# A change to a kernel

A Trainium2 kernel in raw Bass. Each change is traced through the code before it is run; then its result is given, and at the end why.

## The inputs

From the reference program:

~~~python
D_MODEL = 1024
BATCH = 1
SEQ = 256
DEPTH = 2
GRID_W = 64
CTX_LEN = 256
N_MIXERS = 3
N_HEADS = 16
N_KV_HEADS = 4
HEAD_DIM = D_MODEL // N_HEADS
Q_PER_KV = N_HEADS // N_KV_HEADS
QKV_DIM = (N_HEADS + 2 * N_KV_HEADS) * HEAD_DIM
ATTN_SCALE = HEAD_DIM ** -0.5
ROPE_THETA = 10000.0
BLOCK_Q = 128
WINDOW = 128
NA_WIN_H = 8
NA_WIN_W = 16
N_GROUPS = 4
EXPERTS_PER_GROUP = 8
N_EXPERTS = N_GROUPS * EXPERTS_PER_GROUP
TOP_K_IN_GROUP = 2
EXPERT_HIDDEN = D_MODEL // 2
MOE_BLOCK = 128
NORM_EPS = 1e-6
NEG_INF = -1e30
N_A_LAYERS = (DEPTH + N_MIXERS - 1) // N_MIXERS
N_B_LAYERS = (DEPTH + N_MIXERS - 2) // N_MIXERS
N_C_LAYERS = DEPTH // N_MIXERS
CHUNK = 64
BRANCH_W = 512
N_BRANCH = 3
EPS = 1e-6
SG_BLOCK = 128
SG_GROUPS = 4
SG_GROUP_W = BRANCH_W // SG_GROUPS
MLA_HEADS = 8
MLA_NOPE = 64
MLA_ROPE = 32
MLA_QK = MLA_NOPE + MLA_ROPE
MLA_V = 64
MLA_Q_RANK = 256
MLA_KV_RANK = 128
Q_BLOCK = 128
GLA_HEADS = 4
GLA_DK = 64
GLA_DV = 128
GLA_GATE_RANK = 16
GLA_TAU = 16.0
def setup_inputs(seed=0):
    out = dict(first_inputs(seed))
    for name, value in second_inputs(seed + 1).items():
        if name != "x":
            out[name + "_2"] = value
    return out
def setup_inputs(seed=0):
    import zlib
    import numpy as np
    out = dict(_drawn_inputs(seed))
    spreads = {}
    factors = {'g_attn': 5.827,
     'sink_a': 8.0,
     'gq_b': 8.0,
     'gk_b': 8.0,
     'b_group': 7.531,
     'b_router': 4.623,
     'sg_ln_g_2': 8.0,
     'sg_ln_b_2': 8.0,
     'sg_b_2': 8.0,
     'mla_cq_g_2': 8.0,
     'mla_ckv_g_2': 8.0,
     'mla_q_g_2': 8.0,
     'mla_k_g_2': 8.0,
     'gla_b_gate_2': 2.77,
     'gla_o_g_2': 6.323}
    for name, (base, spread) in spreads.items():
        noise = np.random.default_rng([zlib.crc32(name.encode()), seed]).standard_normal(out[name].shape)
        drawn = base * np.exp(spread * noise) if base else spread * noise
        out[name] = __import__('jax').numpy.asarray(drawn.astype(out[name].dtype))
    for name, factor in factors.items():
        out[name] = (out[name] * factor).astype(out[name].dtype)
    return out
~~~

## The kernel

This version passes the check below. Parts that the changes do not touch are left out, as marked.

~~~python
from contextlib import ExitStack
import concourse.bass as bass
from concourse import mybir
F32 = mybir.dt.float32
I32 = mybir.dt.int32
BF16 = mybir.dt.bfloat16
ALU = mybir.AluOpType
ACT = mybir.ActivationFunctionType
AX = mybir.AxisListType.X
P = 128
D = 1024
KD = D // P
NT = 4
LAT = 2
HEADS, KV, HD = 16, 4, 64
QKV_COLS = (HEADS + 2 * KV) * HD
GROUPS, EXPERTS = 4, 32
PER_GROUP = EXPERTS // GROUPS
HID = D // 2
EPS = 1e-6
NEG = -1e30
TOKENS = (NT * P, LAT * P)
# ... lines 23 to 25 left out
NB = [block_count(t) for t in TOKENS]
NBMAX = max(NB)
BW = 512
MH, MN, MR, MV = 8, 64, 32, 64
MQK = MN + MR
# ... lines 31 to 57 left out
SLOTS = 6
# ... lines 59 to 61 left out
    def due(sem, n=1):
        taken[sem.name] = (taken[sem.name] if sem.name in taken else 0) + n
        return taken[sem.name]
    def one(sem):
        given[sem.name] = so_far(sem) + 1
        return 1
    def so_far(sem):
        return given[sem.name] if sem.name in given else 0
    return due, one, so_far
def build(nc, t, out):
    ctx = ExitStack()
    with ctx:
        def sb(name, shape, dt=F32):
            return ctx.enter_context(nc.sbuf_tensor(name, shape, dt))
        def sem(name):
# ... lines 77 to 83 stand in the diff
        xc = sb("xc", [P, LAT, D])
# ... lines 85 to 92 stand in the diff
        def C(name):
            a, n = CONSTS[name]
            return cst[:, a:a + n]
        def cut(a, n, *dims, parts=P):
            v = big[0:parts, a:a + n]
            if len(dims) == 2:
                return v.rearrange("p (a b) -> p a b", a=dims[0])
            if len(dims) == 3:
                return v.rearrange("p (a b c) -> p a b c", a=dims[0], b=dims[1])
            return v
        def X(tile):
            return xl[:, tile, :] if tile < LAT else xc[:, tile - LAT, :]
        HT = cut(0, 4096, KD, NT * P)
        QP = cut(0, 2048, HEADS, P, parts=HD)
        QRt = cut(2048, 2048, HEADS, P, parts=HD)
        ROWS = cut(4096, 6144, NT, QKV_COLS)
        ADA = cut(4096, 6144, parts=2)
        SCR = 10240
        Hb = [cut(SCR + D * i, D) for i in range(2)]
        RP = cut(SCR, 1280, 20, HD)
        RPT = cut(SCR + 1280, 1280, 20, HD)
        KRt = cut(12800, 1024, KV, 2 * P, parts=HD)
        KPt = cut(13824, 1024, KV, 2 * P, parts=HD)
        PR = cut(14848, 1024, 2, 512)
# ... lines 117 to 122 stand in the diff
        XE = [cut(0 + D * i, D) for i in range(2)]
        XT = [cut(2048 + D * i, D, KD, P) for i in range(2)]
        SG = [cut(4096 + HID * i, HID) for i in range(2)]
        AC = [cut(5120 + HID * i, HID) for i in range(2)]
        AT = [cut(6144 + HID * i, HID, 4, P) for i in range(2)]
        YS = [cut(7168 + D * i, D) for i in range(2)]
        R0 = 12800
        def rt(n, *dims):
            nonlocal R0
            R0 += n
            return cut(R0 - n, n, *dims)
# ... lines 134 to 137 left out
        CNT, NBE, CA, CB = rt(32), rt(32), rt(32), rt(32)
        DST = rt(8, NT, 2)
        BIX, RIX = rt(8, NT, 2), rt(8, NT, 2)
        CMP = rt(8 * NBMAX, 8, NBMAX)
        OHR = rt(8 * P, 8, P)
        OHB = rt(8 * NBMAX, 8, NBMAX)
        assert R0 <= 16896
        BE = cut(0, NBMAX * 32, NBMAX, 32)
        BEF = cut(1408, NBMAX)
# ... lines 147 to 159 left out
        QK, SQ = rt(2 * MH * MQK, 2 * MH, MQK), rt(2 * MH * MQK, 2 * MH, MQK)
# ... lines 161 to 165 left out
        KMT = xc[0:MQK, :, :].rearrange("p t d -> p (t d)").rearrange("p (h n) -> p h n", h=MH)
        QMT = [PROJ[0:MQK, i, C_V:C_V + D].rearrange("p (h n) -> p h n", h=MH) for i in range(LAT)]
# ... lines 168 to 189 left out
        tm = [col(4) for _ in range(6)]
        hss, hrs = col(32), col(32)
        cosr, sinr, ra, rb = (col(32).rearrange("p (t c) -> p t c", t=LAT) for _ in range(4))
        posf = col(2)
        posi = sb("posi", [P, LAT], I32)
        dec = col(8)
        marks_col = col(8)
        banks = [ctx.enter_context(nc.psum_tensor(f"bank{i}", [P, 512], F32)) for i in range(8)]
        BANK_A, BANK_D, BANK_O = banks[0:3], banks[3:6], banks[6:8]
        w_in = [sem(f"weights_slot{i}") for i in range(SLOTS)]
        s_unitA, s_unitD = sem("unit_for_scalar"), sem("unit_for_vector")
        s_outA, s_outD = sem("unit_taken_by_scalar"), sem("unit_taken_by_vector")
        s_cst = sem("constants_loaded")
# ... lines 203 to 208 stand in the diff
        s_bada = sem("ada_bias_loaded")
# ... lines 210 to 229 left out
        s_gexp, s_gx = sem("router_exp"), sem("router_shifted")
# ... lines 231 to 243 stand in the diff
        s_p2 = sem("second_vectors_loaded")
# ... lines 245 to 254 left out
        stream = []
        def put(name, src):
            stream.append((name, src))
        def kmajor(w, c0, n):
            return w.rearrange("(k p) n -> p k n", p=P)[:, :, c0:c0 + n]
        for layer in range(2):
            for c in range(12):
                put(("ada", layer, c), kmajor(t["w_ada"][layer], c * 512, 512))
        moe_at = []
        for layer in range(2):
# ... lines 265 to 268 left out
            moe_at.append(len(stream))
            stream.extend([("moe", layer, i)] for i in range(3 * NB[layer]))
        IN_CHUNKS = [(c, min(512, C_GATE - c)) for c in range(0, C_GATE, 512)]
        for layer in range(2):
            for c, n in IN_CHUNKS:
                put(("in", layer, c), kmajor(t["w_in_2"][layer], c, n))
            for b in range(BRANCHES):
                for c in range(2):
                    put(("gate", layer, b, c), kmajor(t["w_in_2"][layer], C_GATE + b * D + c * 512, 512))
                put(("branch", layer, b), kmajor(t["w_branch_2"][layer, b], 0, D))
# ... lines 279 to 284 stand in the diff
            return (2 * NT + tile + 1) if layer == 0 else (3 * NT + LAT + tile + 1)
        @block.tensor
        def _(pe):
# ... lines 288 to 291 left out
            def unit(which):
                bk, _, out_s = rings[which]
# ... lines 294 to 300 left out
                    pe.wait_ge(rings[which][2], count[which])
# ... lines 302 to 308 stand in the diff
            ident = C("ident")
            def turn_rows(rows, which_units):
                for half, which in enumerate(which_units):
# ... lines 312 to 327 left out
            def norm_turn(tiles):
                for i, tile in enumerate(tiles):
                    pe.wait_ge(s_h, due(s_h))
                    turn_rows(Hb[i % 2], "AD")
            def attention(layer, tile):
# ... lines 333 to 372 left out
                def pv(h):
# ... lines 374 to 379 left out
                    for j, kt in enumerate(tiles):
# ... lines 381 to 386 left out
                for s in range(HEADS + 2):
# ... lines 388 to 390 left out
                        turn_p(s - 1)
# ... lines 392 to 413 stand in the diff
                        wv = []
# ... lines 415 to 423 stand in the diff
                                                   start=(k == 0), stop=(k == KD - 1))
                        ins.then_inc(s_g, 1)
                        pe.wait_ge(wv[1][1], wv[1][2])
                        for k in range(KD):
                            ins = nc.tensor.matmul(banks[3][:, :], XT[j][:, k, :], wv[1][0][:, k * HID:(k + 1) * HID],
# ... lines 429 to 457 stand in the diff
                    w = w.rearrange("p (k n) -> p k n", k=KD)
# ... lines 459 to 466 left out
            for layer in range(2):
# ... lines 468 to 474 left out
                for tile in range(NT):
                    pe.wait_ge(s_rows, due(s_rows))
                    src = RP if tile < LAT else ROWS[:, tile, :].rearrange("p (h d) -> p h d", d=HD)
# ... lines 478 to 513 left out
                        nc.tensor.matmul(u[:, tile * 32:tile * 32 + 32], C("before") if i == tile else C("ones"),
                                         MS[:, i, :], start=(i == 0), stop=(i == tile), skip_group_check=True)
# ... lines 516 to 527 left out
            for layer in range(2):
# ... lines 529 to 607 left out
                for tile in range(LAT):
# ... lines 609 to 615 left out
                    nc.tensor.matmul(u[:, 0:256], C("ones")[0:1, :], BGU[:, :], start=False, stop=True).then_inc(s_unitD, 1)
# ... lines 617 to 619 left out
                    nc.tensor.matmul(u[:, 256:512], C("same64"), LA, start=True, stop=True).then_inc(s_unitD, 1)
# ... lines 621 to 659 left out
                for n, c0 in enumerate((C_U, C_ZB, C_ZC)):
# ... lines 661 to 669 left out
                    for c in range(2):
                        w, at_ = weights(("gate", layer, n, c))
                        w = w.rearrange("p (k n) -> p k n", k=KD)
                        for tile in range(LAT):
# ... lines 674 to 677 left out
                            b0 = n * D + c * 512
                            nc.tensor.matmul(u[:, :], C("ones")[0:1, :], BG[:, b0:b0 + 512], start=False, stop=True).then_inc(s_unitA, 1)
# ... lines 680 to 708 left out
        def _(act):
            due, one, so_far = counters()
            count = {"A": 0}
            def take():
                count["A"] += 1
                act.wait_ge(s_unitA, count["A"])
# ... lines 715 to 723 stand in the diff
                for i, tile in enumerate(tiles):
# ... lines 725 to 727 left out
                    nc.scalar.activation(ss[:, i:i + 1], ss[:, i:i + 1], ACT.Copy, scale=1.0 / D, bias=EPS).then_inc(s_a, one(s_a))
# ... lines 729 to 738 left out
            for layer in range(2):
# ... lines 740 to 764 left out
                norm_sums(range(tiles), X)
# ... lines 766 to 793 stand in the diff
            nc.scalar.activation(cosr, rb, ACT.Sin).then_inc(s_ad, 1)
# ... lines 795 to 797 left out
            for layer in range(2):
# ... lines 799 to 809 left out
                for tile in range(LAT):
                    for c0 in (C_ZA, C_ZB, C_ZC):
                        v = PROJ[:, tile, c0:c0 + BW]
                        nc.scalar.activation(v, v, ACT.Silu).then_inc(s_silus, 1)
# ... lines 814 to 855 left out
        def _(dve):
# ... lines 857 to 870 left out
            def bc(v, *shape):
                return v.to_broadcast(list(shape))
            def inverse_root(dst):
# ... lines 874 to 880 stand in the diff
                    u = take()
# ... lines 882 to 889 left out
            def modulated(tiles, store):
                for i, tile in enumerate(tiles):
# ... lines 892 to 914 left out
            def rope(tile, h0, h1):
                n = h1 - h0
                src = ROWS[:, tile, :].rearrange("p (h d) -> p h d", d=HD)[:, h0:h1, :]
                cos = C("cos").rearrange("p (t d) -> p t d", t=LAT)[:, tile, :]
                sin = C("sin").rearrange("p (t d) -> p t d", t=LAT)[:, tile, :]
                V.tensor_tensor(RP[:, h0:h1, :], src, bc(cos.unsqueeze(1), P, n, HD), ALU.mult).then_inc(s_v, one(s_v))
# ... lines 921 to 930 left out
            def head_norm(tile, h0):
# ... lines 932 to 936 left out
                V.tensor_reduce(hss[:, 0:n], sq, AX, ALU.add).then_inc(s_v, one(s_v))
# ... lines 938 to 940 left out
                V.tensor_tensor(rows, rows, bc(hrs[:, 0:n].unsqueeze(2), P, n, HD), ALU.mult).then_inc(s_v, one(s_v))
# ... lines 942 to 948 left out
            def heads_out(dst, scale=1.0):
                u = take()
                V.tensor_scalar(dst, u[0:HD, :].rearrange("p (k n) -> p k n", k=4), scale, None, ALU.mult).then_inc(s_outD, one(s_outD))
            def attention(layer, tile):
# ... lines 953 to 959 left out
                for s in range(HEADS + 1):
                    if s < HEADS:
# ... lines 962 to 964 left out
                        V.tensor_reduce(mx[:, s:s + 1], u[:, 0:n], AX, ALU.max).then_inc(s_v, one(s_v))
# ... lines 966 to 980 left out
                for half in range(2):
                    dve.wait_ge(s_o, due(s_o))
                    V.tensor_tensor(ROWS[:, tile, half * 512:(half + 1) * 512].rearrange("p (h d) -> p h d", d=HD),
                                              BANK_O[half][:, :].rearrange("p (h d) -> p h d", d=HD),
                                              bc(rinv[:, half * 8:half * 8 + 8].unsqueeze(2), P, 8, HD), ALU.mult).then_inc(s_otaken, one(s_otaken))
                    dve.wait_ge(s_otaken, so_far(s_otaken))
            def route(layer, tiles):
                nb = NBMAX
# ... lines 989 to 997 left out
                def first(dst, values, top, order, n, tmp):
                    V.tensor_tensor(tmp, values, b(top, n), ALU.is_equal).then_inc(s_v, one(s_v))
                    dve.wait_ge(s_v, so_far(s_v))
                    V.tensor_tensor(tmp, tmp, bc(order.unsqueeze(1), P, tiles, n), ALU.mult).then_inc(s_v, one(s_v))
                    dve.wait_ge(s_v, so_far(s_v))
                    V.tensor_reduce(km, tmp, AX, ALU.max).then_inc(s_v, one(s_v))
                    dve.wait_ge(s_v, so_far(s_v))
                    V.tensor_tensor(dst, tmp, b(km, n), ALU.is_equal).then_inc(s_v, one(s_v))
                    dve.wait_ge(s_v, so_far(s_v))
                V.tensor_reduce(gm, lgg, AX, ALU.max).then_inc(s_v, one(s_v))
# ... lines 1008 to 1019 left out
                V.tensor_reduce(m1, LM[:, T, :], AX, ALU.max).then_inc(s_v, one(s_v))
# ... lines 1021 to 1024 left out
                V.tensor_reduce(m2, LM[:, T, :], AX, ALU.max).then_inc(s_v, one(s_v))
# ... lines 1026 to 1029 left out
                V.tensor_tensor(EG[:, T, 4:5], m2.unsqueeze(2), m1.unsqueeze(2), ALU.subtract).then_inc(s_gx, one(s_gx))
                dve.wait_ge(s_gexp, due(s_gexp))
                r = EG[:, T, 4]
                V.tensor_reduce(a, EG[:, T, 0:4], AX, ALU.add).then_inc(s_v, one(s_v))
# ... lines 1034 to 1049 left out
                for j in range(1, tiles):
                    V.scalar_tensor_tensor(NBE, CNT, float(P * j), NBE, ALU.is_gt, ALU.add).then_inc(s_v, one(s_v))
                    dve.wait_ge(s_v, so_far(s_v))
                src, dst = CA, CB
                V.tensor_copy(src, NBE).then_inc(s_v, one(s_v))
                dve.wait_ge(s_v, so_far(s_v))
                for step in (1, 2, 4, 8, 16):
                    V.tensor_copy(dst[:, 0:step], src[:, 0:step]).then_inc(s_v, one(s_v))
                    dve.wait_ge(s_v, so_far(s_v))
                    V.tensor_tensor(dst[:, step:32], src[:, step:32], src[:, 0:32 - step], ALU.add).then_inc(s_v, one(s_v))
                    dve.wait_ge(s_v, so_far(s_v))
                    src, dst = dst, src
                end = src
                V.tensor_tensor(BE[0:1], bc(C("blk")[0:1, 0:nb].unsqueeze(2), 1, nb, 32),
                                     bc(end[0:1, :].unsqueeze(1), 1, nb, 32), ALU.is_ge).then_inc(s_v, one(s_v))
# ... lines 1065 to 1071 stand in the diff
                V.scalar_tensor_tensor(POS[:, T, :], bc(NBE.unsqueeze(1), P, tiles, 32), float(P),
                                            POS[:, T, :], ALU.mult, ALU.add).then_inc(s_v, one(s_v))
                dve.wait_ge(s_v, so_far(s_v))
                for j, oh in enumerate((OH1, OH2)):
                    V.tensor_tensor(TE[:, T, :], POS[:, T, :], oh[:, T, :], ALU.mult).then_inc(s_v, one(s_v))
                    dve.wait_ge(s_v, so_far(s_v))
                    V.tensor_reduce(DST[:, T, j], TE[:, T, :], AX, ALU.add).then_inc(s_v, one(s_v))
# ... lines 1079 to 1081 left out
                n8 = 2 * tiles
# ... lines 1083 to 1085 left out
                V.tensor_tensor(CMP[:, 0:n8, :], bc(dv.unsqueeze(2), P, n8, nb), bc(C("blk128").unsqueeze(1), P, n8, nb), ALU.is_ge).then_inc(s_v, one(s_v))
                dve.wait_ge(s_v, so_far(s_v))
                V.tensor_reduce(bv, CMP[:, 0:n8, :], AX, ALU.add).then_inc(s_v, one(s_v))
# ... lines 1089 to 1091 left out
                V.scalar_tensor_tensor(rv, bv, -float(P), dv, ALU.mult, ALU.add).then_inc(s_v, one(s_v))
                dve.wait_ge(s_v, so_far(s_v))
                V.tensor_tensor(OHR[:, 0:n8, :], bc(rv.unsqueeze(2), P, n8, P), bc(C("iota").unsqueeze(1), P, n8, P), ALU.is_equal).then_inc(s_v, one(s_v))
                dve.wait_ge(s_v, so_far(s_v))
                V.tensor_tensor(OHB[:, 0:n8, :], bc(bv.unsqueeze(2), P, n8, nb), bc(C("blk")[:, 0:nb].unsqueeze(1), P, n8, nb), ALU.is_equal).then_inc(s_v, one(s_v))
                dve.wait_ge(s_v, so_far(s_v))
                for tile in range(tiles):
                    ins = V.tensor_scalar(OHB[:, 2 * tile:2 * tile + 2, :], OHB[:, 2 * tile:2 * tile + 2, :],
                                          C("tokid")[:, tile:tile + 1], None, ALU.mult)
                ins.then_inc(s_ohr, one(s_ohr))
# ... lines 1102 to 1108 stand in the diff
                modulated(list(range(NT)), False)
                dve.wait_ge(s_outA, marks["qkv", layer])
# ... lines 1111 to 1131 left out
                for tile in range(tiles):
                    gate = MG if tile < LAT else MA
                    for c in range(2):
                        cs = slice(c * 512, (c + 1) * 512)
                        u = take()
                        V.tensor_tensor(Hb[c][:, 0:512], u[:, :], gate[:, cs], ALU.mult).then_inc(s_outD, one(s_outD))
# ... lines 1138 to 1141 left out
                V.memset(mark(), 0.0).then_inc(s_par_free, one(s_par_free))
                modulated(list(range(tiles)), True)
# ... lines 1144 to 1165 stand in the diff
                    dve.wait_ge(s_yg[tile % 2], due(s_yg[tile % 2], 32))
                    V.tensor_scalar(y1, y1, wts[:, tile, 0:1], None, ALU.mult).then_inc(s_v, one(s_v))
# ... lines 1168 to 1184 left out
            for tile in range(LAT):
                ins = V.tensor_scalar(ra[:, tile, :], C("inv"), posf[:, tile:tile + 1], None, ALU.mult)
# ... lines 1187 to 1208 left out
            def square_sum(dst, v, n):
                V.tensor_tensor(SQF[:, 1024:1024 + n], v, v, ALU.mult).then_inc(s_v, one(s_v))
                dve.wait_ge(s_v, so_far(s_v))
                V.tensor_reduce(dst, SQF[:, 1024:1024 + n], AX, ALU.add).then_inc(s_v, one(s_v))
                dve.wait_ge(s_v, so_far(s_v))
            for layer in range(2):
# ... lines 1215 to 1229 left out
                for tile in range(LAT):
                    dve.wait_ge(s_ad, due(s_ad))
                    v = PROJ[:, tile, C_V:C_V + BW]
                    V.tensor_reduce(hss[:, 0:1], v, AX, ALU.add).then_inc(s_v, one(s_v))
# ... lines 1234 to 1256 left out
                for tile in range(LAT):
# ... lines 1258 to 1279 left out
                    V.tensor_copy(QK[:, MH:2 * MH, MN:MQK],
                                       bc(PROJ[:, tile, C_KR:C_KR + MR].unsqueeze(1), P, MH, MR)).then_inc(s_v, one(s_v))
# ... lines 1282 to 1296 left out
                    x1, x2 = QK[:, :, MN:MN + 16], QK[:, :, MN + 16:MQK]
# ... lines 1298 to 1305 left out
                    for h4 in range(4):
                        u = take()
                        dst = QMT[tile][:, h4 * 4:h4 * 4 + 4, :] if h4 < 2 else KMT[:, (h4 - 2) * 4:(h4 - 2) * 4 + 4, tile * P:(tile + 1) * P]
                        V.tensor_copy(dst, u[0:MQK, :].rearrange("p (h n) -> p h n", h=4)).then_inc(s_outD, one(s_outD))
                for tile in range(LAT):
                    n = P * (tile + 1)
                    for s in range(MH + 1):
                        if s < MH:
# ... lines 1314 to 1316 left out
                            V.tensor_reduce(mx[:, s:s + 1], u[:, 0:n], AX, ALU.max).then_inc(s_v, one(s_v))
# ... lines 1318 to 1325 left out
                    V.tensor_tensor(SQF[:, 0:512].rearrange("p (h d) -> p h d", h=MH),
                                              BANK_O[0][:, :].rearrange("p (h d) -> p h d", h=MH),
                                              bc(rinv[:, 0:MH].unsqueeze(2), P, MH, MV), ALU.mult).then_inc(s_otaken, one(s_otaken))
# ... lines 1329 to 1334 left out
                for tile in range(LAT):
# ... lines 1336 to 1366 left out
                    V.tensor_tensor(ATM, u[:, :].rearrange("p (h n) -> p h n", h=GH),
                                        bc(C("cum64").unsqueeze(1), P, GH, P), ALU.mult).then_inc(s_outD, one(s_outD))
# ... lines 1369 to 1389 left out
                    V.tensor_reduce(hss[:, 0:GH], sq3, AX, ALU.add).then_inc(s_v, one(s_v))
# ... lines 1391 to 1393 left out
                    V.tensor_tensor(o3, o3, bc(hrs[:, 0:GH].unsqueeze(2), P, GH, GV), ALU.mult).then_inc(s_v, one(s_v))
                    dve.wait_ge(s_v, so_far(s_v))
                    V.tensor_tensor(o3, o3, bc(OG.unsqueeze(1), P, GH, GV), ALU.mult).then_inc(s_v, one(s_v))
# ... lines 1397 to 1429 left out
        @block.gpsimd
# ... lines 1431 to 1436 stand in the diff
                src = t[name] if name == "c_ctx" else t[name][0]
                pool.dma_start(cT[:, :, k_s], src.rearrange("(k p) -> p k", p=P),
# ... lines 1439 to 1448 left out
            def vectors(pairs):
# ... lines 1450 to 1453 left out
                for dst, row in pairs:
                    load_vector(dst, row, s_par)
            def mod(layer, s, which):
                return mod_d[layer, s, which * D:(which + 1) * D]
            for layer in range(2):
# ... lines 1459 to 1479 left out
                vectors([(MG, mod(layer, 0, 5)), (MA, mod(layer, 1, 5))])
# ... lines 1481 to 1520 stand in the diff
            pool.dma_start(posi[:, :], t["positions_2"][0].rearrange("(t p) -> p t", p=P),
# ... lines 1522 to 1542 left out
        def _(sp):
            sp.dma_start(cst[:, :], t["consts"]).then_inc(s_cst, 16)
            sp.dma_start(xl[:, :, :], t["x"][0].rearrange("(t p) d -> p t d", p=P)).then_inc(s_x, 16)
            sp.dma_start(xc[:, :, :], t["ctx"][0].rearrange("(t p) d -> p t d", p=P)).then_inc(s_x, 16)
            def load(n):
                name, src = stream[n]
                dst = ring[:, n % SLOTS, 0:src.shape[1] * src.shape[2]].rearrange("p (k n) -> p k n", k=src.shape[1])
# ... lines 1550 to 1587 stand in the diff
            sp.wait_ge(s_xr, 3 * NT + 2 * LAT + 3 * LAT)
            sp.dma_start(out[0].rearrange("(t p) d -> p t d", p=P), xl[:, :, :]).then_inc(s_out, 16)
            sp.wait_ge(s_out, 16)
def constants():
# ... lines 1592 to 1599 left out
    put("before", k < m)
# ... lines 1601 to 1641 left out
~~~

## The check

Each version is built for the chip and then run in the instruction-level simulator with its race detector on. The run must end, and the outputs must be finite and agree with the reference within bounds. A version can fail by a data race, a semaphore race, a deadlock, NaN or inf, wrong values, a read of memory that it has not written, or a refusal by the build. The simulator fills memory that was never written with NaN and refuses most reads of bytes that still belong to an earlier tile. The race detector takes semaphore waits and drains, with what follows from them, as order. Queue order serves between TensorE's matmuls and transposes, except in the row-tile case below; on another engine it does not order a compute instruction's write after an earlier compute instruction's read, whatever the distance. It also counts as data races, when nothing orders them, two engines on one PSUM bank and 32-partition quadrant, reads included; two matmuls from different row tiles of one tiling mode into one bank and quadrant; and two Pool instructions in which different Q7 cores both read or both write the same 16 partitions, the cores being counted from each operand's start partition. A wait on an engine's compute instruction covers its earlier compute instructions. Most reads of SBUF or PSUM bytes last written under another tensor's name are refused, padding included.

## Change 1, to the kernel above

~~~diff
--- before.py
+++ after.py
@@ -77,7 +77,7 @@
             return ctx.enter_context(nc.semaphore(name))
         mod_d = nc.dram_tensor("mod_d", [2, 2, 6 * D], F32).ap()
         h_d = nc.dram_tensor("h_d", [NT * P, D], F32).ap()
-        y_d = [nc.dram_tensor(f"y_d{i}", [NB[i] * P, D], F32).ap() for i in range(2)]
+        y_d = nc.dram_tensor("y_d", [NBMAX * P, D], F32).ap()
         ring = sb("ring", [P, SLOTS, SLOT])
         cst = sb("cst", [P, CONST])
         xl = sb("xl", [P, LAT, D])
@@ -85,8 +85,8 @@
         ACTV = 21504
         big = sb("big", [P, ACTV])
         small = sb("small", [P, 448])
-        blke = sb("blke", [1, NBMAX], I32)
-        slot_tok = sb("slot_tok", [P, NBMAX + 1], I32)
+        blke = sb("blke", [1, NBMAX + 1], I32)
+        slot_tok = sb("slot_tok", [P, NBMAX + 2], I32)
         gidx = sb("gidx", [P, 2], I32)
         dest_i = sb("dest_i", [P, NT, 2], I32)
         junk = sb("junk", [P, D], BF16)
@@ -117,6 +117,7 @@
         PT = cut(15872, 1024, 2, 512)
         MA, MB, MG = cut(16896, D), cut(17920, D), cut(18944, D)
         GQK = cut(19968, 128, 2, HD)
+        ZERO = cut(20480, D)
         WRT = cut(20096, 288, KD, 36)
         BRT = cut(20384, 36)
         SINK = cut(20424, HEADS)
@@ -203,6 +204,7 @@
         s_c = sem("conditions_loaded")
         s_xr = sem("x_updated")
         s_sum, s_root = sem("mean_squares_ready"), sem("roots_ready")
+        s_zero, s_zeroed = sem("zeros_ready"), sem("results_zeroed")
         s_step = sem("gather_steps")
         s_p1 = sem("layer_vectors_loaded")
         s_silu_c = sem("conditions_silu")
@@ -231,13 +233,11 @@
         s_map = sem("slot_map_ready")
         s_blk = sem("block_experts_ready")
         s_dst = sem("destinations_ready")
-        s_idx = [sem("gather_index0"), sem("gather_index1")]
-        s_xe = [sem("xe0_gathered"), sem("xe1_gathered")]
-        s_xt, s_xtA, s_xtD = sem("xe_turned"), sem("xt_by_scalar"), sem("xt_by_vector")
-        s_g, s_u, s_sg, s_act = sem("gate_unit"), sem("up_unit"), sem("gate_silu"), sem("hidden_rows")
-        s_at, s_atc, s_y = sem("hidden_turned"), sem("hidden_t_copied"), sem("y_units")
-        s_yA, s_yD = sem("y_by_scalar"), sem("y_by_vector")
-        s_yst = [sem("y_stored0"), sem("y_stored1")]
+        names = ("turned", "turned_by_scalar", "turned_by_vector", "gate", "up", "silu", "hidden", "hidden_turned",
+                 "hidden_copied", "result", "result_by_scalar", "result_by_vector")
+        expert_sems = [[[sem(f"e{layer}_index{j}") for j in range(2)], [sem(f"e{layer}_rows{j}") for j in range(2)],
+                        [sem(f"e{layer}_stored{j}") for j in range(2)], [sem(f"e{layer}_weights{j}") for j in range(SLOTS)]]
+                       + [sem(f"e{layer}_{n}") for n in names] for layer in range(2)]
         s_yg = [sem("y_gathered0"), sem("y_gathered1")]
         s_v = sem("vector_chain")
         s_a = sem("scalar_chain")
@@ -279,6 +279,10 @@
             for c in range(2):
                 put(("out2", layer, c), kmajor(t["w_out_2"][layer], c * 512, 512))
         at = {item[0]: n for n, item in enumerate(stream)}
+        arrival = []
+        for n, item in enumerate(stream):
+            before = arrival[n - SLOTS] if n >= SLOTS else 0
+            arrival.append(before + (0 if item[0][0] == "moe" else 1))
         last_use = {}
         marks = {}
         def xr_combined(layer, tile):
@@ -302,7 +306,7 @@
             def weights(name):
                 n = at[name]
                 s = n % SLOTS
-                pe.wait_ge(w_in[s], 16 * (n // SLOTS + 1))
+                pe.wait_ge(w_in[s], 16 * arrival[n])
                 return ring[:, s, :], n
             def release(n, which):
                 last_use[n] = (rings[which][1], count[which])
@@ -392,22 +396,20 @@
                     if s >= 2:
                         pv(s - 2)
             def experts(layer):
-                base = sum(NB[:layer])
+                s_idx, s_xe, s_yst, s_we, s_xt, s_xtA, s_xtD, s_g, s_u, s_sg, s_act, s_at, s_atc, s_y, s_yA, s_yD = expert_sems[layer]
                 taken("A")
                 taken("D")
                 pe.wait_ge(s_otaken, o_units[0])
-                x0 = 16 * ((NB[0] // 2 + 1) * layer)
-                x1 = 16 * (NB[0] // 2 * layer)
-                xt0 = base + layer
+                pe.wait_ge(s_blk, layer + 1)
+                pairs = pe.value_load(blke[0:1, NBMAX:NBMAX + 1], min_val=1, max_val=NB[layer] // 2)
                 def turn(j, gathered):
                     pe.wait_ge(s_xe[j], gathered)
                     for k in range(KD):
                         ins = nc.tensor.transpose(banks[k // 4][:, (k % 4) * P:(k % 4 + 1) * P],
                                                   XE[j][:, k * P:(k + 1) * P], ident)
                     ins.then_inc(s_xt, 1)
-                turn(0, x0 + 16)
+                turn(0, 16)
                 pos0 = moe_at[layer]
-                n_iter = NB[layer] // 2
                 def body(i):
                     for j in range(2):
                         b = 2 * i + j
@@ -415,9 +417,9 @@
                         for r in range(3):
                             pos = pos0 + 3 * j + r
                             s = pos % SLOTS
-                            wv.append((ring[:, s, :], w_in[s], 16 * (pos // SLOTS + 1) + 16 * i))
-                        pe.wait_ge(s_xtA, xt0 + b + 1)
-                        pe.wait_ge(s_xtD, xt0 + b + 1)
+                            wv.append((ring[:, s, :], s_we[s], 16 * i + 16))
+                        pe.wait_ge(s_xtA, b + 1)
+                        pe.wait_ge(s_xtD, b + 1)
                         pe.wait_ge(wv[0][1], wv[0][2])
                         for k in range(KD):
                             ins = nc.tensor.matmul(banks[2][:, :], XT[j][:, k, :], wv[0][0][:, k * HID:(k + 1) * HID],
@@ -429,29 +431,30 @@
                                                    start=(k == 0), stop=(k == KD - 1))
                         ins.then_inc(s_u, 1)
                         if j == 0:
-                            turn(1, x1 + 16 + 16 * i)
+                            turn(1, 16 + 16 * i)
                         else:
-                            turn(0, x0 + 32 + 16 * i)
-                        pe.wait_ge(s_act, base + b + 1)
+                            turn(0, 32 + 16 * i)
+                        pe.wait_ge(s_act, b + 1)
                         for k in range(4):
                             ins = nc.tensor.transpose(banks[4][:, k * P:(k + 1) * P], AC[j][:, k * P:(k + 1) * P], ident)
                         ins.then_inc(s_at, 1)
-                        pe.wait_ge(s_atc, base + b + 1)
+                        pe.wait_ge(s_atc, b + 1)
                         pe.wait_ge(wv[2][1], wv[2][2])
-                        pe.wait_ge(s_yA, base + b + 1)
-                        pe.wait_ge(s_yD, base + b + 1)
+                        pe.wait_ge(s_yA, b + 1)
+                        pe.wait_ge(s_yD, b + 1)
                         for half in range(2):
                             for k in range(4):
                                 ins = nc.tensor.matmul(banks[5 + half][:, :], AT[j][:, k, :],
                                                        wv[2][0][:, k * D + half * 512:k * D + half * 512 + 512],
                                                        start=(k == 0), stop=(k == 3))
                         ins.then_inc(s_y, 1)
-                with pe.Fori(0, n_iter) as i:
-                    body(i)
-                pe.wait_ge(s_yA, base + NB[layer] + 1)
-                pe.wait_ge(s_yD, base + NB[layer] + 1)
-                pe.wait_ge(s_xtA, xt0 + NB[layer] + 1)
-                pe.wait_ge(s_xtD, xt0 + NB[layer] + 1)
+                with pe.Fori(0, NB[layer] // 2) as i:
+                    with pe.If(i < pairs):
+                        body(i)
+                pe.wait_ge(s_yA, 2 * pairs + 1)
+                pe.wait_ge(s_yD, 2 * pairs + 1)
+                pe.wait_ge(s_xtA, 2 * pairs + 1)
+                pe.wait_ge(s_xtD, 2 * pairs + 1)
             def project(names, lhs, tiles_of, ring_name):
                 for name, tiles in zip(names, tiles_of):
                     w, n = weights(name)
@@ -715,9 +718,6 @@
                 return BANK_A[(count["A"] - 1) % len(BANK_A)]
             def copy_out(dst, src, scale=1.0):
                 nc.scalar.activation(dst, src, ACT.Copy, scale=scale).then_inc(s_outA, 1)
-            act.sem_inc(s_yA, 1)
-            for j in range(2):
-                act.sem_inc(s_yst[j], 16)
             act.wait_ge(s_c, 32)
             nc.scalar.activation(cT, cT, ACT.Silu).then_inc(s_silu_c, 1)
             def norm_sums(tiles, x_of):
@@ -766,28 +766,33 @@
                 rows_to_ht(range(tiles))
                 act.wait_ge(s_gx, due(s_gx))
                 nc.scalar.activation(EG[:, 0:tiles, :], EG[:, 0:tiles, :], ACT.Exp).then_inc(s_gexp, 1)
-                base = sum(NB[:layer])
-                xt0 = base + layer
+                s_idx, s_xe, s_yst, s_we, s_xt, s_xtA, s_xtD, s_g, s_u, s_sg, s_act, s_at, s_atc, s_y, s_yA, s_yD = expert_sems[layer]
+                act.wait_ge(s_blk, layer + 1)
+                pairs = act.value_load(blke[0:1, NBMAX:NBMAX + 1], min_val=1, max_val=NB[layer] // 2)
+                act.sem_inc(s_yA, 1)
+                for j in range(2):
+                    act.sem_inc(s_yst[j], 16)
                 def xt_half(n, j):
                     act.wait_ge(s_xt, n)
                     nc.scalar.activation(XT[j][:, 0:4, :], banks[0][:, :].rearrange("p (k n) -> p k n", k=4),
                                          ACT.Copy).then_inc(s_xtA, 1)
-                xt_half(xt0 + 1, 0)
+                xt_half(1, 0)
                 with act.Fori(0, NB[layer] // 2) as i:
-                    for j in range(2):
-                        b = 2 * i + j
-                        act.wait_ge(s_g, base + b + 1)
-                        nc.scalar.activation(SG[j], banks[2][:, :], ACT.Silu).then_inc(s_sg, 1)
-                        xt_half(xt0 + b + 2, 1 - j)
-                        act.wait_ge(s_at, base + b + 1)
-                        nc.scalar.activation(AT[j], banks[4][:, :].rearrange("p (k n) -> p k n", k=4),
-                                             ACT.Copy).then_inc(s_atc, 1)
-                        act.wait_ge(s_y, base + b + 1)
-                        act.wait_ge(s_yst[j], 16 * (base // 2 + i + 1))
-                        nc.scalar.activation(YS[j][:, 0:512], banks[5][:, :], ACT.Copy).then_inc(s_yA, 1)
-                        act.wait_ge(s_yA, base + b + 2)
-                        act.wait_ge(s_yD, base + b + 2)
-                        act.dma_start(y_d[layer][bass.ds(b * P, P), :], YS[j]).then_inc(s_yst[j], 16)
+                    with act.If(i < pairs):
+                        for j in range(2):
+                            b = 2 * i + j
+                            act.wait_ge(s_g, b + 1)
+                            nc.scalar.activation(SG[j], banks[2][:, :], ACT.Silu).then_inc(s_sg, 1)
+                            xt_half(b + 2, 1 - j)
+                            act.wait_ge(s_at, b + 1)
+                            nc.scalar.activation(AT[j], banks[4][:, :].rearrange("p (k n) -> p k n", k=4),
+                                                 ACT.Copy).then_inc(s_atc, 1)
+                            act.wait_ge(s_y, b + 1)
+                            act.wait_ge(s_yst[j], 16 * (i + 1))
+                            nc.scalar.activation(YS[j][:, 0:512], banks[5][:, :], ACT.Copy).then_inc(s_yA, 1)
+                            act.wait_ge(s_yA, b + 2)
+                            act.wait_ge(s_yD, b + 2)
+                            act.dma_start(y_d[bass.ds(b * P, P), :], YS[j]).then_inc(s_yst[j], 16)
             norm_sums(range(LAT), X)
             act.wait_ge(s_da, due(s_da))
             act_done = nc.scalar.activation(sinr, ra, ACT.Sin)
@@ -874,7 +879,6 @@
                 dve.wait_ge(s_root, due(s_root))
                 V.reciprocal(dst, dst).then_inc(s_v, one(s_v))
                 dve.wait_ge(s_v, so_far(s_v))
-            dve.sem_inc(s_yD, 1)
             for layer in range(2):
                 dve.wait_ge(s_bada, 32 * (layer + 1))
                 for c in range(12):
@@ -1065,7 +1069,12 @@
                 dve.wait_ge(s_v, so_far(s_v))
                 V.tensor_reduce(BEF[0:1, :], BE[0:1], AX, ALU.add).then_inc(s_v, one(s_v))
                 dve.wait_ge(s_v, so_far(s_v))
-                V.tensor_scalar(blke[:, :], BEF[0:1, :], float(EXPERTS - 1), None, ALU.min).then_inc(s_blk, one(s_blk))
+                V.tensor_scalar(blke[:, 0:nb], BEF[0:1, :], float(EXPERTS - 1), None, ALU.min)
+                V.tensor_scalar(BE[0:1, 0, 0:nb // 2], C("blk")[0:1, 0:nb:2], end[0:1, 31:32], None, ALU.is_lt).then_inc(s_v, one(s_v))
+                dve.wait_ge(s_v, so_far(s_v))
+                V.tensor_reduce(BEF[0:1, 0:1], BE[0:1, 0, 0:nb // 2], AX, ALU.add).then_inc(s_v, one(s_v))
+                dve.wait_ge(s_v, so_far(s_v))
+                V.tensor_copy(blke[:, nb:nb + 1], BEF[0:1, 0:1]).then_inc(s_blk, one(s_blk))
                 dve.wait_ge(s_blk, so_far(s_blk))
                 V.tensor_tensor(NBE, end, NBE, ALU.subtract).then_inc(s_v, one(s_v))
                 dve.wait_ge(s_v, so_far(s_v))
@@ -1102,7 +1111,7 @@
                 u = take()
                 V.tensor_copy(slot_tok[:, 0:nb], u[:, 0:nb]).then_inc(s_outD, one(s_outD))
                 dve.wait_ge(s_outD, so_far(s_outD))
-                V.memset(slot_tok[:, nb:nb + 1], 0).then_inc(s_map, one(s_map))
+                V.memset(slot_tok[:, nb:nb + 2], 0).then_inc(s_map, one(s_map))
             for layer in range(2):
                 last = layer == 1
                 tiles = LAT if last else NT
@@ -1144,22 +1153,24 @@
                 dve.wait_ge(s_hst[0], due(s_hst[0], 16))
                 dve.wait_ge(s_hst[1], due(s_hst[1], 16))
                 route(layer, tiles)
-                base = sum(NB[:layer])
-                xt0 = base + layer
+                s_idx, s_xe, s_yst, s_we, s_xt, s_xtA, s_xtD, s_g, s_u, s_sg, s_act, s_at, s_atc, s_y, s_yA, s_yD = expert_sems[layer]
+                pairs = dve.value_load(blke[0:1, NBMAX:NBMAX + 1], min_val=1, max_val=NB[layer] // 2)
+                dve.sem_inc(s_yD, 1)
                 def xt_half(n, j):
                     dve.wait_ge(s_xt, n)
                     V.tensor_copy(XT[j][:, 4:8, :], banks[1][:, :].rearrange("p (k n) -> p k n", k=4)).then_inc(s_xtD, 1)
-                xt_half(xt0 + 1, 0)
+                xt_half(1, 0)
                 with dve.Fori(0, NB[layer] // 2) as i:
-                    for j in range(2):
-                        b = 2 * i + j
-                        dve.wait_ge(s_sg, base + b + 1)
-                        dve.wait_ge(s_u, base + b + 1)
-                        V.tensor_tensor(AC[j], SG[j], banks[3][:, :], ALU.mult).then_inc(s_act, 1)
-                        xt_half(xt0 + b + 2, 1 - j)
-                        dve.wait_ge(s_y, base + b + 1)
-                        dve.wait_ge(s_yst[j], 16 * (base // 2 + i + 1))
-                        V.tensor_copy(YS[j][:, 512:1024], banks[6][:, :]).then_inc(s_yD, 1)
+                    with dve.If(i < pairs):
+                        for j in range(2):
+                            b = 2 * i + j
+                            dve.wait_ge(s_sg, b + 1)
+                            dve.wait_ge(s_u, b + 1)
+                            V.tensor_tensor(AC[j], SG[j], banks[3][:, :], ALU.mult).then_inc(s_act, 1)
+                            xt_half(b + 2, 1 - j)
+                            dve.wait_ge(s_y, b + 1)
+                            dve.wait_ge(s_yst[j], 16 * (i + 1))
+                            V.tensor_copy(YS[j][:, 512:1024], banks[6][:, :]).then_inc(s_yD, 1)
                 dve.wait_ge(s_par, due(s_par, 32))
                 for tile in range(tiles):
                     y1, y2 = cut(2048 * (tile % 2), D), cut(2048 * (tile % 2) + D, D)
@@ -1431,6 +1442,7 @@
         def _(pool):
             due, one, so_far = counters()
             G = nc.gpsimd
+            G.memset(ZERO, 0.0).then_inc(s_zero, 1)
             def load_vector(dst, row, s, n=16):
                 pool.dma_start(dst, row.partition_broadcast(dst.shape[0])).then_inc(s, n)
             for k_s, name in ((0, "c"), (1, "c_ctx")):
@@ -1481,40 +1493,38 @@
                 pool.wait_ge(s_map, layer + 1)
                 pool.wait_ge(s_hst[0], 32 if layer == 0 else 48)
                 pool.wait_ge(s_hst[1], 32 if layer == 0 else 48)
-                base = sum(NB[:layer])
-                xt0 = base + layer
-                nb = NB[layer]
-                def gather(b, j, before):
+                s_idx, s_xe, s_yst, s_we, s_xt, s_xtA, s_xtD, s_g, s_u, s_sg, s_act, s_at, s_atc, s_y, s_yA, s_yD = expert_sems[layer]
+                pool.wait_ge(s_blk, layer + 1)
+                pairs = pool.value_load(blke[0:1, NBMAX:NBMAX + 1], min_val=1, max_val=NB[layer] // 2)
+                def gather(b, j, copies):
                     pool.sem_inc(s_step, 1)
-                    G.tensor_copy(gidx[:, j:j + 1], slot_tok[:, bass.ds(b, 1)] if not isinstance(b, int)
-                                  else slot_tok[:, b:b + 1]).then_inc(s_idx[j], 1)
-                    pool.wait_ge(s_idx[j], before + 1)
+                    G.tensor_copy(gidx[:, j:j + 1], slot_tok[:, b:b + 1] if isinstance(b, int)
+                                  else slot_tok[:, bass.ds(b, 1)]).then_inc(s_idx[j], 1)
+                    pool.wait_ge(s_idx[j], copies)
                     pool.sem_inc(s_step, 1)
                     G.indirect_dma_start(XE[j], None, h_d, bass.IndirectOffsetOnAxis(gidx[:, j:j + 1].bitcast(mybir.dt.uint32), 0)).then_inc(s_xe[j], 16)
-                b0 = (NB[0] // 2 + 1) * layer
-                b1 = NB[0] // 2 * layer
-                gather(0, 0, b0)
-                gather(1, 1, b1)
-                with pool.Fori(1, nb // 2) as i:
-                    pool.wait_ge(s_xt, xt0 + 2 * i - 1)
-                    pool.wait_ge(s_xe[0], 16 * b0 + 16 * i)
-                    gather(2 * i, 0, b0 + i)
-                    pool.wait_ge(s_xt, xt0 + 2 * i)
-                    pool.wait_ge(s_xe[1], 16 * b1 + 16 * i)
-                    gather(2 * i + 1, 1, b1 + i)
-                pool.wait_ge(s_xt, xt0 + nb - 1)
-                pool.wait_ge(s_xe[0], 16 * (b0 + nb // 2))
-                gather(nb, 0, b0 + nb // 2)
-                pool.wait_ge(s_xt, xt0 + nb + 1)
-                pool.wait_ge(s_xtA, xt0 + nb + 1)
-                pool.wait_ge(s_xtD, xt0 + nb + 1)
+                gather(0, 0, 1)
+                gather(1, 1, 1)
+                with pool.Fori(1, NB[layer] // 2 + 1) as i:
+                    with pool.If(i < pairs + 1):
+                        pool.wait_ge(s_xt, 2 * i - 1)
+                        pool.wait_ge(s_xe[0], 16 * i)
+                        gather(2 * i, 0, i + 1)
+                        pool.wait_ge(s_xt, 2 * i)
+                        pool.wait_ge(s_xe[1], 16 * i)
+                        gather(2 * i + 1, 1, i + 1)
+                pool.wait_ge(s_xt, 2 * pairs + 1)
+                pool.wait_ge(s_xtA, 2 * pairs + 1)
+                pool.wait_ge(s_xtD, 2 * pairs + 1)
+                pool.wait_ge(s_xe[1], 16 * pairs + 16)
                 for j in range(2):
-                    pool.wait_ge(s_yst[j], 16 * ((base + nb) // 2 + 1))
+                    pool.wait_ge(s_yst[j], 16 * pairs + 16)
+                pool.sem_inc(s_step, 1)
                 for tile in range(tiles):
                     if tile >= 2:
                         pool.wait_ge(s_xr, xr_combined(layer, tile - 2))
                     for j in range(2):
-                        G.indirect_dma_start(cut(2048 * (tile % 2) + D * j, D), None, y_d[layer],
+                        G.indirect_dma_start(cut(2048 * (tile % 2) + D * j, D), None, y_d,
                                              bass.IndirectOffsetOnAxis(dest_i[:, tile, j:j + 1].bitcast(mybir.dt.uint32), 0)).then_inc(s_yg[tile % 2], 16)
             pool.wait_ge(s_xr, xr_combined(1, LAT - 1))
             load_vector(GF, t["g_final"], s_pos2)
@@ -1550,38 +1560,46 @@
                 if n >= SLOTS:
                     sp.wait_ge(*last_use[n - SLOTS])
                 sp.dma_start(dst, src).then_inc(w_in[n % SLOTS], 16)
-            def load_expert(layer, r, n, e):
+            def load_expert(layer, r, n, e, s_we):
                 if r < 2:
                     w = t["w_gate" if r == 0 else "w_up"]
                     src = w[layer, bass.ds(e, 1)].rearrange("o (k p) n -> p (o k) n", p=P)
                 else:
                     src = t["w_down"][layer, bass.ds(e, 1)].rearrange("o (k p) n -> p (o k) n", p=P)
                 dst = ring[:, n % SLOTS, :].rearrange("p (k n) -> p k n", k=src.shape[1])
-                sp.dma_start(dst, src).then_inc(w_in[n % SLOTS], 16)
+                sp.dma_start(dst, src).then_inc(s_we[n % SLOTS], 16)
             n = 0
             for layer in range(2):
                 while n < moe_at[layer]:
                     load(n)
                     n += 1
-                base = sum(NB[:layer])
+                s_idx, s_xe, s_yst, s_we, s_xt, s_xtA, s_xtD, s_g, s_u, s_sg, s_act, s_at, s_atc, s_y, s_yA, s_yD = expert_sems[layer]
+                if layer == 0:
+                    sp.wait_ge(s_zero, 1)
+                    for b in range(0, NBMAX, 8):
+                        n8 = min(8, NBMAX - b)
+                        sp.dma_start(y_d[b * P:(b + n8) * P, :].rearrange("(b p) d -> p b d", p=P),
+                                     ZERO.unsqueeze(1).to_broadcast([P, n8, D])).then_inc(s_zeroed, 16)
+                    sp.wait_ge(s_zeroed, 16 * len(range(0, NBMAX, 8)))
                 sp.wait_ge(s_blk, layer + 1)
+                pairs = sp.value_load(blke[0:1, NBMAX:NBMAX + 1], min_val=1, max_val=NB[layer] // 2)
                 for b in range(2):
                     e = sp.value_load(blke[0:1, b:b + 1], min_val=0, max_val=EXPERTS - 1)
                     for r in range(3):
                         sp.wait_ge(*last_use[n + 3 * b + r - SLOTS])
-                        load_expert(layer, r, n + 3 * b + r, e)
+                        load_expert(layer, r, n + 3 * b + r, e, s_we)
                 with sp.Fori(1, NB[layer] // 2) as i:
-                    for j in range(2):
-                        b = 2 * i + j
-                        e = sp.value_load(blke[0:1, bass.ds(b, 1)], min_val=0, max_val=EXPERTS - 1)
-                        for r, used in enumerate((s_g, s_u, s_y)):
-                            sp.wait_ge(used, base + b - 1)
-                            load_expert(layer, r, n + 3 * j + r, e)
-                m = moe_at[layer] + 3 * NB[layer]
-                for b in (NB[layer] - 2, NB[layer] - 1):
+                    with sp.If(i < pairs):
+                        for j in range(2):
+                            b = 2 * i + j
+                            e = sp.value_load(blke[0:1, bass.ds(b, 1)], min_val=0, max_val=EXPERTS - 1)
+                            for r, used in enumerate((s_g, s_u, s_y)):
+                                sp.wait_ge(used, b - 1)
+                                load_expert(layer, r, n + 3 * j + r, e, s_we)
+                n = moe_at[layer] + 3 * NB[layer]
+                for j in range(2):
                     for r, used in enumerate((s_g, s_u, s_y)):
-                        last_use[moe_at[layer] + 3 * b + r] = (used, base + b + 1)
-                n = m
+                        last_use[n - SLOTS + 3 * j + r] = (used, 2 * pairs)
             while n < len(stream):
                 load(n)
                 n += 1
~~~

### Trace

1. The hunks in order.
- `y_d`: two DRAM tensors become one of NBMAX*P rows.
- `blke` grows to NBMAX+1 and `slot_tok` to NBMAX+2 int32 columns.
- `ZERO = cut(20480, D)` is a new view of `big`.
- New semaphores `s_zero` and `s_zeroed`; the expert semaphores become `expert_sems[layer]`.
- `arrival` counts the static loads per slot, and `weights` waits on it.
- PE `experts`: `pairs` from `blke`, counts from zero, body under `pe.If(i < pairs)`.
- Scalar and Vector: initial `sem_inc` moved into the layer, the same If.
- `route`: pair count into `blke[:, nb]`; `slot_tok` memset two columns wide.
- Pool: ZERO memset, gather loop to NB//2+1 under If, new tail waits.
- SP: zeroing of `y_d`, expert loads on `s_we`, `last_use` with `2*pairs`.

2. Names and space. Each layer's list holds four lists and 12 semaphores, and 16 names are unpacked. Position by position, `turned`, `turned_by_scalar`, `turned_by_vector` meet `s_xt, s_xtA, s_xtD`; `gate, up, silu, hidden` meet `s_g, s_u, s_sg, s_act`; `hidden_turned, hidden_copied` meet `s_at, s_atc`; the results meet `s_y, s_yA, s_yD`. One layer has 2+2+2+6+12 = 24 semaphores, two have 48, and 18 were removed. With `s_zero` and `s_zeroed` the growth is 32 against 256 per core; the other creations are partly left out, so the total cannot be formed. SBUF grows by 8 bytes per partition plus padding.

3. ZERO spans 20480 to 21504, exactly ACTV. SINK ends at 20440, BRT at 20420 and WRT at 20384, so none of these three overlaps. Views at 147 to 159 and 161 to 165 are left out. Could a second-half write there meet the zeroing DMA's read? SP runs `sp.wait_ge(s_zeroed, ...)` before any expert load; PE waits on those loads, and everything later hangs on PE. That orders it. The memset is ordered before the DMA by `s_zero`.

4. Zeroing DMAs. The source is [P, n8, D] with a zero step in the middle; the destination is a distinct row per (p, b). The Trainium skill's page on DMA allows a source to repeat and forbids only repeated destinations. The outermost dim is 128, and the semaphore wait is for the full total of all the DMAs, so sharing one semaphore is sound. Scalar's stores to `y_d` follow `s_y`, hence PE's `s_we` wait, hence SP's issue after `s_zeroed`. Ordered.

5. The count in `route`. `BE` holds `blk >= end`, reduced into `BEF`, which gives an expert number, so `blk` is the block index. The new test is even block `< end[0:1, 31:32]`. For 17 used blocks the even ones are 0 to 16, giving 9 pairs; for 16 they are 0 to 14, giving 8. That is ceil(total/2), at least 1, within `max_val` if `block_count` bounds the total, as it already had to. The count is exact in fp32.
Is there a hazard in the unsignalled `V.tensor_scalar(blke[:, 0:nb], BEF...)` followed by a reduce that overwrites `BEF[0:1, 0:1]`? Between them the next `tensor_scalar` increments `s_v`, and `dve.wait_ge(s_v, ...)` follows; a wait on an engine's compute instruction covers earlier compute instructions of that engine. The new `BE` write comes after a waited reduce. `blke` and `blke[:, nb]` are covered by `s_blk`. Operands are fp32 views on partition 0, and the int32 outputs are in SBUF.

6. Reads of `blke[NBMAX]`. PE, Scalar, Pool and SP each wait `s_blk >= layer + 1` before `value_load`; Vector waits on `s_blk` in `route`. Can layer 1's write meet a layer-0 read? PE's read precedes its signalled matmuls; Scalar's and Vector's precede `s_xtA` and `s_xtD`; Pool's precedes gathers that raise `s_xe`; SP's last `value_load` precedes loads that raise `s_we`. Vector waits on their consequences (`s_yg`, units) before the next route. Closed. The new waiters on `s_blk >= 1` are likewise finished before it reaches 2.
Can the early waits on `s_blk` starve Vector? Scalar's wait comes after its `s_gexp`, where it formerly waited on `s_xt`. PE's is in `experts`, where it formerly waited for a gather that needs `s_map`, later than `s_blk`. No new cycle.

7. Weight ring. Slots are `pos % 6`, and 3*NB is a multiple of 6 because NB is even (the loops step by pairs). For i=0, slot waits are 16; for i=1, 32; at the last trip 16*pairs. SP loads each slot once before its loop and once per trip 1..pairs-1: total 16*pairs. Load at i=1, j=0 waits `s_g >= 1`, so block 0 has used its slot and has passed its own `s_we` wait. At general i, the wait `2i+j-1` is the completion of block 2i+j-2, the previous user. No wait can be met by another load.
After the loop, `last_use[n-6..n-1]` is (`s_g`, `s_u`, `s_y` for two blocks, 2*pairs), all reached. `w_in` receives only `load`, and `arrival[n]` counts just those: a moe item adds 0, so the first load after it on that slot expects the old count plus one. Exact.

8. PE turns. `turn(0,16)` makes `s_xt` 1; trip i makes 2i+2 (XE1) and 2i+3 (XE0). First trip: `turn(1,16)`, then `turn(0,32)`; last trip, i=pairs-1: `turn(1,16*pairs)`, `turn(0,16*pairs+16)`. Final `s_xt` is 2*pairs+1. Pool gathers 0 and 1, then 2i and 2i+1 for i=1..pairs. XE0 therefore gets pairs+1 gathers, 16*pairs+16, as the last turn needs; no hang. Before gather 2i Pool waits `s_xt >= 2i-1`, the turn of block 2i-2; before 2i+1 it waits 2i, the turn of block 2i-1. Both are the last readers. `gidx` is rewritten only after `s_xe[j] >= 16*i`, so each earlier index DMA is finished. `s_idx[j]` reaches i+1 by copy i+1.

9. Bounds of the extra gather. The largest i is NB//2, so b reaches NB+1. With NB = NBMAX that is column nb+1, the last of `slot_tok`, which the widened memset sets to 0. For the smaller layer the columns are written from `u[:, 0:nb]` or by that memset. XE1's extra gather is never turned; does it race with the result gathers into `cut(0..)`? `pool.wait_ge(s_xe[1], 16 * pairs + 16)` waits for it. XE0's last gather is followed by its turn, waited by `s_xt >= 2*pairs+1`.

10. Other expert counts. Scalar adds 1 to `s_yA` and 16 to each `s_yst`; Vector adds 1 to `s_yD`. At block 0 PE needs 1 and 1; the store needs 2 and 2; the last store needs 2*pairs+1. `s_yst[j]` waits 16*(i+1): 16 at first, 16*pairs in the last trip, and ends at 16*pairs+16, Pool's tail wait. One store is in flight per semaphore. `xt_half(b+2)` writes XT[1-j] only after the turn queued behind block b's up matmuls, so block b-1's reads are over. Banks 0 and 1 are retransposed after `s_xtA/s_xtD >= b+1`. PE's tail waits equal the final counts. All engines skip the same number of trips.

11. Shared `y_d`. Are rows never stored this layer gathered? Destinations lie in used blocks below `end`, all stored; other rows hold zeros or old finite data. Layer 1's stores come after Vector consumed layer 0's `s_yg`, so no DRAM race.

12. Weighing. Every count closes at first, middle and last trip. Remaining doubts are the left-out views near 20480 before the zeroing, unseen uses of the renamed semaphores, and the builder's acceptance of If on loop values. The riskiest new access is the extra XE1 gather, closed by `pool.wait_ge(s_xe[1], 16 * pairs + 16)`. The forecast is a pass.

Verdict before the run: it passes the check (chance of passing: 84 in 100).

### Result

The version passed the check.

## Why change 1 passed

A near version was refused by the build:

~~~text
negative_wait: it waits on a semaphore against a negative constant, or a register that may be negative, for which a chip waits for ever: leave such a wait out: ['SP_tmp_8477', 'SP_tmp_8610']
~~~

From that version to this one (the hunks that bear on the fault; 7 others are left out):

~~~diff
--- before.py
+++ after.py
@@ -1590,5 +1600,5 @@
                 for j in range(2):
                     for r, used in enumerate((s_g, s_u, s_y)):
-                        last_use[n - SLOTS + 3 * j + r] = (used, 2 * pairs - 1 + j)
+                        last_use[n - SLOTS + 3 * j + r] = (used, 2 * pairs)
             while n < len(stream):
                 load(n)
~~~

The fragile place is the record that later static loads wait on: `last_use[n - SLOTS + 3 * j + r] = (used, 2 * pairs)`. The first six loads after each layer's expert stream wait on it, the static ones through `sp.wait_ge(*last_use[n - SLOTS])`, with `pairs` held in a register. The line holds because `s_g`, `s_u` and `s_y` all end at 2*pairs. PE gets there without those loads, so the wait frees both blocks' slots and cannot hang, and `2 * pairs` subtracts nothing.

The near version had `2 * pairs - 1 + j`. At j=1 that equals 2*pairs; at j=0 it is 2*pairs - 1. The build refused two SP registers, likely the j=0 value once per layer; the message does not name the lines.

The rule comes from the message: a wait against a register that may be negative is refused. With `min_val=1` the true value is at least 1, so the check likely does not carry that lower bound through the subtraction. The wait `b - 1` in the SP loop stands in the version that passed, so it was accepted. The 7 other differing hunks are not printed; they are left out as not bearing on the fault.

On a chip. No chip run of this version is shown, and a pass in the simulator leaves that open.

The trace in hindsight. The forecast was right. Step 7 decided it: the recorded waits of 2*pairs on `s_g`, `s_u` and `s_y` are all reached, and each slot's `s_we` total is 16*pairs. It tested whether the count is reached, and did not ask whether a wait value in a register could be taken as negative, which is where the near version failed. Step 12 named the extra XE1 gather as riskiest instead.

The recounts hold: 32 added semaphores, final `s_xt` 2*pairs+1, `s_yst` 16*pairs+16, last gather column NB+1.

Steps 2 and 3 rested on left-out lines, and the evenness of NB in step 7 was inferred from the pair loops. The pass settles the doubts about `If` on loop values and the unseen views near 20480 for the checker.

To carry over. When a static wait count becomes an expression on a loaded register, check both that the semaphore reaches it and that no subtraction lets the build treat it as possibly negative; a slightly later count that is still reached, as `2 * pairs` here, avoids the subtraction.
